# A change to a kernel

A Trainium2 kernel in Tile. Each change is traced through the code before it is run; then its result is given, and at the end why.

## The inputs

From the reference program:

~~~python
D_MODEL = 1024
BATCH = 1
SEQ = 512
DEPTH = 1
HEAD_DIM = 64
DIFF_HEADS = 8
DIFF_VDIM = 2 * HEAD_DIM
NSA_HEADS = 16
NSA_GROUPS = 4
NSA_HPG = NSA_HEADS // NSA_GROUPS
CMP_BLOCK = 32
CMP_STRIDE = 16
CMP_HIDDEN = 256
SEL_BLOCK = 64
SEL_TOP = 16
WINDOW = 512
FORCED_SCORE = 1e4
D_FF = 4 * D_MODEL
ROPE_THETA = 10000.0
EPS = 1e-6
Q_BLOCK = 128
DIFF_QK = DIFF_HEADS * 2 * HEAD_DIM
DIFF_V = DIFF_HEADS * DIFF_VDIM
NSA_Q = NSA_HEADS * HEAD_DIM
NSA_KV = NSA_GROUPS * HEAD_DIM
NSA_GATE = NSA_HEADS * 3
MERGE_GATE = 2 * D_MODEL
COLUMN_SPLITS = (DIFF_QK, DIFF_QK, DIFF_V, NSA_Q, NSA_KV, NSA_KV, NSA_KV, NSA_KV, NSA_KV, NSA_KV, NSA_GATE, MERGE_GATE)
D_IN = DIFF_QK * 2 + DIFF_V + NSA_Q + 6 * NSA_KV + NSA_GATE + MERGE_GATE
DEPTH_2 = 2
N_HEADS_A = D_MODEL // HEAD_DIM
WIDTH_A = N_HEADS_A * HEAD_DIM
N_Q_HEADS_B = D_MODEL // HEAD_DIM
N_KV_HEADS_B = 4
GROUP_B = N_Q_HEADS_B // N_KV_HEADS_B
WIDTH_B = N_Q_HEADS_B * HEAD_DIM
WINDOW_2 = 128
def setup_inputs(seed=0):
    out = dict(first_inputs(seed))
    for name, value in second_inputs(seed + 1).items():
        if name != "x":
            out[name + "_2"] = value
    return out
def setup_inputs(seed=0):
    import zlib
    import numpy as np
    out = dict(_drawn_inputs(seed))
    spreads = {}
    factors = {'ln_mix_g': 3.172,
     'diff_q_norm_g': 5.131,
     'diff_k_norm_g': 6.444,
     'diff_lambda_q1': 8.0,
     'diff_lambda_k2': 3.293,
     'diff_subln_g': 5.649,
     'nsa_q_norm_g': 8.0,
     'nsa_k_norm_g': 8.0,
     'cmp_pos_k': 8.0,
     'cmp_pos_v': 3.539,
     'ln_mlp_g': 3.121,
     'norm_a_g_2': 8.0,
     'b_forget_2': 8.0,
     'qnorm_a_g_2': 8.0,
     'knorm_a_g_2': 8.0,
     'kv_norm_g_2': 8.0,
     'knorm_b_g_2': 8.0,
     'norm_b_g_2': 8.0,
     'qnorm_b_g_2': 8.0,
     'sinks_2': 55.136}
    for name, (base, spread) in spreads.items():
        noise = np.random.default_rng([zlib.crc32(name.encode()), seed]).standard_normal(out[name].shape)
        drawn = base * np.exp(spread * noise) if base else spread * noise
        out[name] = __import__('jax').numpy.asarray(drawn.astype(out[name].dtype))
    for name, factor in factors.items():
        out[name] = (out[name] * factor).astype(out[name].dtype)
    return out
~~~

## The kernel

This version passes the check below. Parts that the changes do not touch are left out, as marked.

~~~python
import math
from contextlib import ExitStack
import numpy as np
import concourse.bass as bass
import concourse.tile as tile
from concourse import mybir
from concourse._compat import with_exitstack
F32 = mybir.dt.float32
F32R = mybir.dt.float32r
I32 = mybir.dt.int32
AF = mybir.ActivationFunctionType
ALU = mybir.AluOpType
AX = mybir.AxisListType
P = 128
S = 512
D = 1024
NT = 4
EPS = 1e-6
BIG = 1e30
def _const_layout():
    off, cur = {}, 0
    for name, n in (("ident", 128), ("mc", 512), ("mcmp", 128), ("cos", 128), ("sin", 128),
                    ("cosc", 32), ("sinc", 32), ("ms", 256), ("invf", 8), ("u", 512)):
        off[name] = (cur, n)
        cur += n
    return off, cur
# ... lines 27 to 55 left out
def two_pi_parts(n=7, bits=8):
# ... lines 57 to 59 left out
    for _ in range(n):
# ... lines 61 to 63 left out
        out.append(float(v))
# ... lines 65 to 67 left out
class Pipe:
    def __init__(self):
        self.units = []
    def push(self, *stages):
        self.units.append(stages)
        n = len(self.units) - 1
        for k in range(max(0, n - 5), n + 1):
            if n - k < len(self.units[k]) and self.units[k][n - k] is not None:
                self.units[k][n - k]()
class Net:
    def __init__(self, ctx, tc, a, cst, out):
# ... lines 79 to 81 left out
        self.cp = ctx.enter_context(tc.tile_pool(name="cp", bufs=1))
        self.sp = ctx.enter_context(tc.tile_pool(name="sp", bufs=1))
        self.pp = ctx.enter_context(tc.tile_pool(name="pp", bufs=1, space=psum))
        self.dp = ctx.enter_context(tc.tile_pool(name="dp", bufs=1, space=bass.MemoryType.DRAM))
        self.n = 0
        self.wn = 0
        self.cst_dram = cst
        self.c_off, _ = _const_layout()
        w = self.c_off["cos"][0]
        ct = self.cp.tile([P, w], F32, name="consts")
# ... lines 92 to 94 left out
        self.mhalf = self.cp.tile([P, 16], F32, name="mhalf")
        nc.gpsimd.memset(self.mhalf, -0.5)
    BUFS = dict(fa=4, yb=4, v8=2, q4=3, wh=4, wr=2, xk=4, pc=1, T3=3, T2=3, T1=3, T0=3, p0=1, p1=2, st=4, sg=3,
                nw=4, oy=3, tab=4, sm=8, sa=16, sd=16)
    POOL = (1, 2)
    PBUFS = dict(dn=3, s=2, tp=2, pv=1)
    def t(self, tag, shape, dt=F32):
        self.n += 1
        return self.sp.tile(shape, dt, tag=tag, name=f"{tag}_{self.n}", bufs=self.BUFS[tag])
    def ps(self, tag, shape):
        self.n += 1
        return self.pp.tile(shape, F32, tag=tag, name=f"ps{tag}_{self.n}", bufs=self.PBUFS[tag])
    def const(self, tag, first, last):
        o, (p, n) = self.c_off[first][0], self.c_off[last]
# ... lines 109 to 120 left out
    def split(self, hi, lo, x, eng=None):
        self.nc.scalar.copy(hi, x)
        (eng or self.nc.vector).tensor_sub(lo, x, hi.bitcast(F32))
    def split_scaled(self, hi, lo, x, s):
        self.nc.scalar.mul(hi, x, s)
        self.nc.vector.scalar_tensor_tensor(lo, x, s, hi.bitcast(F32), op0=ALU.mult, op1=ALU.subtract)
    def weights(self, w, nk, cols, gain=None, k0=0):
        nc = self.nc
        n = sum(c[1] for c in cols)
        per = 4 if n <= 256 else 3
        res = []
        for k in range(0, nk, per):
            m = min(per, nk - k)
            raw = self.t("wr", [P, m, n])
            o = 0
            for c0, cn in cols:
                nc.sync.dma_start(
                    raw[:, :, o:o + cn],
                    w[(k0 + k) * P:(k0 + k + m) * P, c0:c0 + cn].rearrange("(c p) n -> p c n", p=P))
                o += cn
            step = 2 if n <= 256 else 1
            for i0 in range(0, m, step):
# ... lines 143 to 155 stand in the diff
        nc = self.nc
        (lh, ll), (rh, rl) = left, right
        nc.tensor.matmul(ps, lh, rh, start=start, stop=False)
        nc.tensor.matmul(ps, lh, rl, start=False, stop=False)
        nc.tensor.matmul(ps, ll, rh, start=False, stop=stop)
    def dense_tok(self, x, w, n, evac, single=False):
        nk = sum(len(u) for u in w)
        cut = lambda v, t: tuple(a[:, t * P:(t + 1) * P] for a in v)
        if single:
            for t in range(NT):
                ps = self.ps("dn", [P, 1, n])
                k = 0
                for u in w:
                    for wk in u:
                        self.mm3(ps[:, 0], cut(x[k], t), wk, k == 0, k == nk - 1)
                        k += 1
                evac(ps, t, 1)
            return
        per = 2 if n <= 256 else 1
        pss = [self.ps("dn" if i < 3 else "s", [P, per, n]) for i in range(NT // per)]
        k0 = 0
        for u in w:
            last = k0 + len(u) == nk
            for t in range(NT):
                for i, wk in enumerate(u):
                    self.mm3(pss[t // per][:, t % per], cut(x[k0 + i], t), wk, k0 + i == 0 and t % per == 0,
                             last and i == len(u) - 1 and t % per == per - 1)
                if last and t % per == per - 1:
                    evac(pss[t // per], t - per + 1, per)
            k0 += len(u)
    def dense_feat(self, x, w, m, evac, halves=False):
        nk = sum(len(u) for u in w)
        cut = lambda v, j: tuple(a[:, j * P:(j + 1) * P] for a in v)
        pss = [self.ps("dn", [P, S]) for _ in range(m)]
        if halves:
            for h in range(2):
                for j in range(m):
                    k = 0
                    for u in w:
                        for wk in u:
                            self.mm3(pss[j][:, h * 256:(h + 1) * 256], cut(wk, j),
                                     tuple(v[:, h * 256:(h + 1) * 256] for v in x[k]), k == 0, k == nk - 1)
# ... lines 198 to 201 left out
        k0 = 0
        for u in w:
            last = k0 + len(u) == nk
            for j in range(m):
                for i, wk in enumerate(u):
                    self.mm3(pss[j], cut(wk, j), x[k0 + i], k0 + i == 0, last and i == len(u) - 1)
                if last:
                    evac(j, pss[j])
            k0 += len(u)
    def rstd(self, ss, n, w, eps=None, tag="sd"):
        nc = self.nc
        v = self.sm(w, tag=tag)
        if eps is None:
            nc.gpsimd.tensor_scalar(v, ss, 1.0 / n, EPS, op0=ALU.mult, op1=ALU.add)
        else:
            nc.vector.scalar_tensor_tensor(v, ss, 1.0 / n, eps, op0=ALU.mult, op1=ALU.add)
# ... lines 218 to 220 left out
    def feat_tiles(self, tag):
        tl = [[self.t(tag, [P, 4, S], F32R) for _ in range(2)] for _ in range(2)]
# ... lines 223 to 227 left out
    def norm_tile(self, tl, t, x, ss, g):
        nc = self.nc
        r = self.rstd(ss, D, 1)
        for h in range(2):
            y = self.t("nw", [P, 512])
            xs = x[:, h * 512:(h + 1) * 512]
            if g is None:
# ... lines 235 to 237 left out
            ps = self.ps("tp", [P, 4, P])
            for c in range(4):
                nc.tensor.transpose(ps[:, c], y[:, c * P:(c + 1) * P], self.ident)
            self.split(tl[0][h][:, :, t * P:(t + 1) * P], tl[1][h][:, :, t * P:(t + 1) * P], ps)
    def gain_row(self, ap):
        g = self.t("p0", [P, D])
        self.nc.sync.dma_start(g, ap.partition_broadcast(P))
        return g
    def rope_tab(self, gvec, scale, cos, sin, nt):
        nc = self.nc
        tab = self.t("tab", [P, 2, nt, 64]) if nt > 1 else self.cp.tile([P, 2, nt, 64], F32, name="tabc")
        g = self.sm(64)
        nc.gpsimd.tensor_scalar(g, gvec, scale, None, op0=ALU.mult)
        gn = self.sm(64)
        nc.gpsimd.tensor_scalar(gn, gvec, -scale, None, op0=ALU.mult)
# ... lines 253 to 260 left out
    def head_norm(self, ps, nh):
# ... lines 262 to 266 left out
        nc.vector.tensor_reduce(ss, sq, axis=AX.X, op=ALU.add)
        return v, self.rstd(ss, 64, nh), sq
    def qk_rope(self, ps, tab, t0, nt, dst):
        nc = self.nc
        v, r, sq = self.head_norm(ps.rearrange("p t n -> p (t n)"), nt * 4)
        y = self.t("nw", [P, nt, 4, 64])
        nc.vector.tensor_tensor(y.rearrange("p t h d -> p (t h) d"), v,
                                r.unsqueeze(2).to_broadcast([P, nt * 4, 64]), op=ALU.mult)
        c = tab[:, 0, t0:t0 + nt].unsqueeze(2).to_broadcast([P, nt, 4, 64])
        s = tab[:, 1, t0:t0 + nt].unsqueeze(2).to_broadcast([P, nt, 4, 64])
        u = sq.rearrange("p (t h) d -> p t h d", h=4)
        nc.vector.tensor_tensor(u[:, :, :, 0:32], y[:, :, :, 32:64], s[:, :, :, 0:32], op=ALU.mult)
        nc.vector.tensor_tensor(u[:, :, :, 32:64], y[:, :, :, 0:32], s[:, :, :, 32:64], op=ALU.mult)
        nc.vector.tensor_tensor(y, y, c, op=ALU.mult)
        if isinstance(dst, list):
            for i in range(2):
                nc.vector.tensor_tensor(dst[i], y[:, :, 2 * i:2 * i + 2], u[:, :, 2 * i:2 * i + 2], op=ALU.add)
            return
        nc.vector.tensor_tensor(dst.rearrange("p t (h d) -> p t h d", d=64), y, u, op=ALU.add)
    def q_stacks(self, src, gain=None, tag="st"):
        nc = self.nc
        ps = self.ps("tp", [P, S])
# ... lines 289 to 291 left out
        for h in range(2):
            st = self.t(tag, [P, S], F32R)
            a, b = slice(64 * h, 64 * h + 64), slice(64 - 64 * h, 128 - 64 * h)
            if gain is None:
                nc.scalar.copy(st[a], ps[a])
                nc.vector.tensor_sub(st[b], ps[a], st[a].bitcast(F32))
            else:
                nc.scalar.mul(st[a], ps[a], gain[a])
                nc.vector.scalar_tensor_tensor(st[b], ps[a], gain[a], st[a].bitcast(F32),
                                               op0=ALU.mult, op1=ALU.subtract)
            out.append(st)
        return out
    def k_stacks(self, src):
        nc = self.nc
        ps = self.ps("tp", [P, S])
# ... lines 307 to 309 left out
        for h in range(2):
            xk = self.t("xk", [P, 2, S], F32R)
            a, b = slice(64 * h, 64 * h + 64), slice(64 - 64 * h, 128 - 64 * h)
            self.split(xk[a, 0], xk[a, 1], ps[a])
            nc.sync.dma_start(xk[b].bitcast(F32), xk[a].bitcast(F32))
            out.append((xk[:, 0], xk[:, 1]))
# ... lines 316 to 320 left out
    def score_tile(self, t, q, k, e, st, extra=None):
# ... lines 322 to 324 left out
        ps = self.ps("s", [P, S])
        qt = q[:, t * P:(t + 1) * P]
        nc.tensor.matmul(ps[:, :n], qt, kh[:, :n], start=True, stop=False)
        nc.tensor.matmul(ps[:, :n], qt, kl[:, :n], start=False, stop=(extra is None))
        if extra is not None:
            fq, fk = extra
            nc.tensor.matmul(ps[:, :n], fq[:, t * P:(t + 1) * P], fk[:, :n], start=False, stop=True)
        nc.vector.tensor_tensor_reduce(e, ps[:, :n], self.c["mc"][:, S - n:], 1.0, 3e38,
                                       ALU.add, ALU.min, st[:, t:t + 1])
        nc.scalar.activation(e, e, AF.Exp, bias=st[:, t:t + 1], scale=-1.0, accum_out=st[:, 4 + t:5 + t])
# ... lines 335 to 340 left out
    def p_transposed(self, e):
        nc = self.nc
        res = []
        for js in ((0,), (1,), (2, 3)):
            n = sum(4 - j for j in js) * P
            ps = self.ps("tp", [P, S])
            o = 0
            at = []
            for j in js:
                at.append((o, (4 - j) * P))
# ... lines 351 to 353 left out
            pt = self.t("p0" if js == (0,) else "p1", [P, 2, n], F32R)
            self.split(pt[:, 0], pt[:, 1], ps[:, :n])
            res += [(pt[:, 0, a:a + w], pt[:, 1, a:a + w]) for a, w in at]
        return res
    def pv(self, ov, pt, vs, start, stop):
# ... lines 359 to 368 left out
    def recip_rows(self, st, gate=None, extra=None):
# ... lines 370 to 372 left out
        if gate is not None:
            nc.vector.tensor_tensor(r, r, gate, op=ALU.mult)
        return r
    def load_x(self):
        x = self.a["x"]
        xs = []
        for i in range(2):
            xt = self.t("v8", [P, 2, D])
            for j in range(2):
                self.nc.sync.dma_start(xt[:, j], x[0, (2 * i + j) * P:(2 * i + j + 1) * P, :])
                xs.append(xt[:, j])
        return xs
    def norm_all(self, xs, g):
        tl, x = self.feat_tiles("fa")
        for t in range(NT):
# ... lines 388 to 391 left out
            self.nc.vector.tensor_tensor(s1, ss[:, 0:1], ss[:, 1:2], op=ALU.add)
            self.norm_tile(tl, t, xs[t], s1, g)
        return x
    def sigm2(self, ps):
        th = self.t("nw", [P, S])
        self.nc.scalar.activation(th, ps, AF.Tanh, scale=0.5)
        return th
    def diff_setup(self):
# ... lines 400 to 405 left out
        nc.vector.tensor_tensor(pr[:, 1], lv[:, 2], lv[:, 3], op=ALU.mult)
        d = self.sm(2)
        nc.vector.tensor_reduce(d, pr, axis=AX.X, op=ALU.add)
        e = self.sm(2)
        nc.scalar.activation(e, d, AF.Exp)
        lam_init = 0.8 - 0.6 * math.exp(-0.3 * 0)
        nl = self.cp.tile([P, 1], F32, name="neglam")
        nc.vector.tensor_tensor(nl, e[:, 1:2], e[:, 0:1], op=ALU.subtract)
        nc.vector.tensor_scalar(nl, nl, -lam_init, None, op0=ALU.add)
        self.neglam = nl
        sg = self.cp.tile([P, 1], F32, name="subln")
        nc.scalar.dma_start(sg, a["diff_subln_g"][0].rearrange("(p o) -> p o", o=1))
# ... lines 418 to 430 stand in the diff
            wt = self.weights(w, 8, [(2048 + 256 * p, 256)])
            self.dense_tok(self.h, wt, 256, lambda ps, t0, nt: self.split(
                vs[:, t0:t0 + nt, :, 0, :], vs[:, t0:t0 + nt, :, 1, :],
                ps.rearrange("p t (h e) -> p t h e", e=128)))
        return qk, r, (lambda: part(1, 1024), lambda: part(0, 0), part_v)
    def diff_unit(self, qk, vs, hh, dst):
        nc = self.nc
        w = {}
        def stacks():
            w["q"] = self.q_stacks(lambda t: qk[0][:, t, hh * 128:(hh + 1) * 128])
            w["k"] = self.k_stacks(lambda t: qk[1][:, t, hh * 128:(hh + 1) * 128])
        def softmax():
# ... lines 443 to 445 left out
            for t in range(NT - 1, -1, -1):
# ... lines 447 to 452 left out
                nc.vector.scalar_tensor_tensor(e0[t], e1, c, e0[t], op0=ALU.mult, op1=ALU.add)
            w["e"], w["s"] = e0, s0
        def values():
            pt = self.p_transposed(w["e"])
            o = self.t("oy", [P, NT, 128])
            for tp in range(2):
                po = self.ps("pv", [P, 2, 2, 128])
# ... lines 460 to 473 left out
            nc.vector.tensor_reduce(ss, sq, axis=AX.X, op=ALU.add)
# ... lines 475 to 480 left out
        def finish():
            ps = self.ps("tp", [P, S])
            for t in range(NT):
                nc.tensor.transpose(ps[:, t * P:(t + 1) * P], w["o"][:, t], self.ident)
            hi, lo = dst()
            self.split_scaled(hi, lo, ps, self.subln)
        return stacks, softmax, values, finish
    def y_store(self, tag, small=()):
        tiles = {}
# ... lines 490 to 499 left out
        return get
    def nsa_cmp_in(self, i):
        nc = self.nc
        if i == 0:
            self.kcvc = self.dram("kcvc", [S, 512])
        kc = self.kcvc
        wt = self.weights(self.a["w_in"][0], 8, [(4096 + 256 * i, 256)])
        def ev(ps, t0, nt):
            s = self.t("nw", [P, nt, 256])
            nc.scalar.copy(s, ps)
            nc.sync.dma_start(
# ... lines 511 to 531 stand in the diff
        vs = self.t("v8", [P, NT, 4, 2, 64], F32R)
        wt = self.weights(w, 8, [(c0, 256)], gain=gain)
        self.dense_tok(x or self.h, wt, 256, lambda ps, t0, nt: self.split(
            vs[:, t0:t0 + nt, :, 0, :], vs[:, t0:t0 + nt, :, 1, :],
            ps.rearrange("p t (h e) -> p t h e", e=64)))
        return vs
    def compress(self, i, pos, w1, w2):
        nc = self.nc
        kbs = []
        for half in range(2):
            kb = self.t("xk", [P, 16, 64])
            nc.gpsimd.memset(kb, 0.0)
            for g in range(4):
                src = self.kcvc[16 * half:, 256 * i + g * 64:256 * i + g * 64 + 64]
                nc.sync.dma_start(kb[g * 32:g * 32 + 31],
                                  bass.AP(src.tensor, src.offset, [[16 * 512, 31], [512, 16], [1, 64]]))
            kbs.append(kb.rearrange("p l d -> p (l d)"))
        pn = self.t("sg", [P, 128])
        nc.sync.dma_start(pn[:16], pos.rearrange("(a b) d -> a (b d)", b=2))
        pp = self.ps("tp", [P, S])
# ... lines 552 to 570 stand in the diff
        nc.vector.tensor_tensor(u, u, ps, op=ALU.mult)
# ... lines 572 to 578 stand in the diff
        tp = self.ps("tp", [P, 2, P])
        for c in range(2):
            nc.tensor.transpose(tp[:, c], u[:, c * P:(c + 1) * P], self.ident)
        w2r = self.t("sg", [P, 2, 64])
        nc.sync.dma_start(w2r, w2.rearrange("(c p) d -> p c d", p=P))
        w2s = self.t("sg", [P, 2, 2, 64], F32R)
        self.split(w2s[:, 0], w2s[:, 1], w2r)
        return tp, w2s
    def compress_k(self, uw):
        nc = self.nc
# ... lines 589 to 595 stand in the diff
        nc.scalar.copy(y[:, 0], ps)
        ss = self.sm(1)
        nc.scalar.activation(y[:, 1], y[:, 0], AF.Square, accum_out=ss)
        r = self.rstd(ss, 64, 1)
        nc.vector.tensor_scalar(y[:, 0], y[:, 0], r, None, op0=ALU.mult)
        tab = self.ntabc
        nc.vector.tensor_tensor(y[:, 2, 0:32], y[:, 0, 32:64], tab[:, 1, 0, 0:32], op=ALU.mult)
        nc.vector.tensor_tensor(y[:, 2, 32:64], y[:, 0, 0:32], tab[:, 1, 0, 32:64], op=ALU.mult)
        nc.vector.tensor_tensor(y[:, 0], y[:, 0], tab[:, 0, 0], op=ALU.mult)
        nc.vector.tensor_tensor(y[:, 0], y[:, 0], y[:, 2], op=ALU.add)
        return y[:, 0]
    def compress_k_stack(self, y):
        nc = self.nc
        kps = self.ps("tp", [P, P])
        nc.tensor.transpose(kps[:64], y, self.ident)
        kc = self.cp.tile([P, 2, P], F32R, name="kcmp")
        self.split(kc[:64, 0], kc[:64, 1], kps[:64])
        nc.sync.dma_start(kc[64:].bitcast(F32), kc[:64].bitcast(F32))
        self.kcmp = kc
# ... lines 615 to 621 stand in the diff
            src = hv[:, c].unsqueeze(2).to_broadcast([P, 4, 4, 32])
            self.split(hr[0][:, c], hr[1][:, c], src)
        for g in range(4):
            for k in range(2):
                self.mm3(ps[:, g], tuple(v[:, k, g].rearrange("p a b -> p (a b)") for v in hr),
                         (w2s[:, 0, k], w2s[:, 1, k]), k == 0, k == 1)
        self.split(vc[:, :, 0], vc[:, :, 1], ps)
        self.vcmp = vc
    def nsa_q(self, g):
        nq = self.t("q4", [P, NT, 256])
        wt = self.weights(self.a["w_in"][0], 8, [(3072 + 256 * g, 256)])
        self.dense_tok(self.h, wt, 256, lambda ps, t0, nt: self.qk_rope(
            ps, self.ntab[0], t0, nt, nq[:, t0:t0 + nt]))
        return nq
    def nsa_group(self, g, nq, ystore):
        nc = self.nc
        w = {"q": [None] * 4}
        gv = self.ng.rearrange("p t (h c) -> p t h c", c=3)
        def queries(p):
            w["q"][2 * p:2 * p + 2] = self.q_stacks(lambda t: nq[:, t, p * 128:(p + 1) * 128], tag=("st", "sg")[p])
        def keys():
            w["k"] = self.k_stacks(lambda t: self.nk[g // 2][:, t, g % 2].rearrange("p b d -> p (b d)"))
            queries(0)
        def cmp_scores():
# ... lines 646 to 654 left out
            nc.vector.tensor_tensor(tt, sc, mb, op=ALU.add)
# ... lines 656 to 661 left out
            nc.scalar.activation(t3, t3, AF.Exp, scale=-1.0)
            l = self.sm(16, tag="sa")
            nc.vector.tensor_reduce(l, t3, axis=AX.X, op=ALU.add)
# ... lines 665 to 670 left out
        def cmp_probs():
            tp = self.ps("tp", [P, S])
            for t in range(NT):
                nc.tensor.transpose(tp[:, t * P:(t + 1) * P], w["t"][:, t].rearrange("p h n -> p (h n)"), self.ident)
            pc = self.t("pc", [P, 2, S], F32R)
            self.split(pc[:, 0], pc[:, 1], tp)
            w["p"] = pc
        def unit(hh, b):
            def softmax():
                e, st = self.etiles(), self.sm(8, tag="sa")
                self.scores(w["q"][hh], w["k"][b], e, st)
                self.scale_rows(e, self.recip_rows(st, gate=gv[:, :, 4 * g + hh, 1 + b]))
                w[hh, b] = e
            def values():
                pt = self.p_transposed(w.pop((hh, b)))
                h = hh % 2
                if b == 0:
                    if h == 0:
                        w["y"] = self.t("oy", [P, S])
                    w["o"] = self.ps("pv", [P, S])
                ov = w["o"]
                self.pv(ov, pt, lambda j: self.nvs[b][:, j, g].rearrange("p c d -> p (c d)"), b == 0, False)
# ... lines 693 to 699 left out
                if h == 1:
                    hi, lo = ystore(2 * g + hh // 2)
                    self.split(hi, lo, w["y"])
            return softmax, values
        return keys, lambda: queries(1), cmp_scores, cmp_probs, [unit(hh, b) for hh in range(4) for b in range(2)]
    def block1_mix(self):
# ... lines 706 to 716 left out
        self.dtab = [self.rope_tab(vec["diff_q_norm_g"], -0.125, cos, sin, NT),
# ... lines 718 to 722 left out
        def diff(p, hh):
            qk, vs, _ = pairs[p]
            pipe.push(*self.diff_unit(qk, vs, hh, lambda: yd(2 * p + hh)))
# ... lines 726 to 731 left out
            q()
            diff(p, 1)
            v()
        diff(3, 0)
        self.nsa_cmp_in(0)
        diff(3, 1)
        self.nsa_setup()
        cst = self.const("tab", "cos", "sinc")
        cos, sin = cst["cos"], cst["sin"]
        self.ntab = [self.rope_tab(vec["nsa_q_norm_g"], -0.125, cos, sin, NT),
                     self.rope_tab(vec[1], 1.0, cos, sin, NT),
                     self.rope_tab(vec[2], 1.0, cos, sin, NT)]
# ... lines 744 to 760 stand in the diff
        def proj_diff(c):
            wp = self.weights(a["w_proj_diff"][0], 8, [(256 * c, 256)])
            def ev_p(j, ps):
                s = self.t("nw", [P, S])
                nc.scalar.copy(s, ps)
                nc.sync.dma_start(pd[2 * c + j], s)
            self.dense_feat(ydl, wp, 2, ev_p)
# ... lines 768 to 785 stand in the diff
                    last()
                last = values
                if g < 3:
                    if i == 0:
                        nxt = self.nsa_group(g + 1, nq, yn)
                    if i == 4:
                        nxt[0]()
                    if i == 5:
                        nxt[1]()
                    if i == 7:
# ... lines 796 to 805 stand in the diff
            wp = self.weights(a["w_proj_nsa"][0], 8, [(256 * c, 256)])
            def ev(j, ps):
                k = 2 * c + j
                th = [self.t("nw", [P, S]) for _ in range(2)]
                for i in range(2):
                    nc.sync.dma_start(th[i], ths[i][k])
                pr = self.t("nw", [P, S])
                nc.sync.dma_start(pr, pd[k])
                nc.vector.scalar_tensor_tensor(pr, th[0], 1.0, pr, op0=ALU.add, op1=ALU.mult)
                nc.vector.scalar_tensor_tensor(th[1], th[1], 1.0, ps, op0=ALU.add, op1=ALU.mult)
                th = th[1]
                nc.vector.tensor_tensor(th, th, pr, op=ALU.add)
                self.split_scaled(mt[k][0], mt[k][1], th, 0.5)
            self.dense_feat(ynl, wp, 2, ev)
        return mt
    def out_res(self, mt, w, res_src, evac_last, tags=("v8", "v8"), cut=8):
        nc = self.nc
        r = {}
        def part(k0, k1):
            if k0 == 0:
                r["x"] = x = []
                for tag in tags:
                    for _ in range(1 if tag == "v8" else 2):
                        xt = self.t(tag, [P, 2 if tag == "v8" else 1, D])
                        for j in range(xt.shape[1]):
                            nc.sync.dma_start(xt[:, j], res_src(len(x)))
                            x.append((xt, j))
                r["ss"] = self.sm(16)
            ss = r["ss"]
            xl = [mt(k) for k in range(k0, k1)]
            for c in range(4):
                wt = self.weights(w, k1 - k0, [(256 * c, 256)], k0=k0)
                def ev(ps, t0, nt):
                    cols = slice(256 * c, 256 * c + 256)
                    xt, j = r["x"][t0]
                    if xt.shape[1] == nt or nt == 1:
                        nc.vector.tensor_add(xt[:, j:j + nt, cols], xt[:, j:j + nt, cols], ps)
                    else:
                        for i in range(nt):
                            v = r["x"][t0 + i][0][:, 0, cols]
                            nc.vector.tensor_add(v, v, ps[:, i])
                    if k1 < 8:
                        return
                    for i in range(nt):
                        t = t0 + i
                        xt, j = r["x"][t]
                        if evac_last is None:
                            nc.sync.dma_start(self.out[0, t * P:(t + 1) * P, cols], xt[:, j, cols])
                            continue
                        self.sumsq(xt[:, j, cols], ss[:, t * 4 + c:t * 4 + c + 1])
                        if c == 3:
                            s1 = self.sm(1)
                            nc.vector.tensor_reduce(s1, ss[:, t * 4:t * 4 + 4], axis=AX.X, op=ALU.add)
                            evac_last(t, xt[:, j], s1)
                self.dense_tok(xl, wt, 256, ev, single=(c == 3 and k1 == 8))
# ... lines 861 to 864 left out
    def mlp(self, h, xt, evac_last):
        nc, a = self.nc, self.a
        ss = self.sm(16)
        for qt in range(4):
            act = self.y_store("fa", range(4, 8) if qt % 2 == 0 else range(4))
            for c in range(4):
                wt = self.weights(a["w_mlp_up"][0], 8, [(1024 * qt + 256 * c, 256)])
                def ev(j, ps):
                    hi, lo = act(2 * c + j)
                    r = self.t("nw", [P, S])
                    nc.scalar.activation(r, ps, AF.Relu)
                    nc.vector.tensor_tensor(r, r, ps, op=ALU.mult)
                    self.wn += 1
                    self.split(hi, lo, r, self.nc.gpsimd if self.wn % self.POOL[1] < self.POOL[0] else None)
                self.dense_feat(h, wt, 2, ev, halves=(qt == 0 and c == 0))
            al = [act(k) for k in range(8)]
            for c in range(4):
                wt = self.weights(a["w_mlp_down"][0], 8, [(256 * c, 256)], k0=8 * qt)
                def ev(ps, t0, nt):
                    xv, j = xt[t0]
                    x = xv[:, j:j + nt, 256 * c:256 * c + 256]
                    nc.vector.tensor_add(x, x, ps)
                    if qt < 3:
                        return
                    for i in range(nt):
                        t = t0 + i
                        self.sumsq(x[:, i], ss[:, t * 4 + c:t * 4 + c + 1])
                        if c == 3:
                            s1 = self.sm(1)
                            nc.vector.tensor_reduce(s1, ss[:, t * 4:t * 4 + 4], axis=AX.X, op=ALU.add)
                            evac_last(t, xt[t][0][:, xt[t][1]], s1)
                self.dense_tok(al, wt, 256, ev, single=(qt == 3 and c == 3))
    def fox_inproj(self, gi, fl):
        nc, a = self.nc, self.a
        w = a["w_in_a_2"][0]
        qk, r = [None, None], {}
        def part(i, c0):
            qk[i] = self.t("q4", [P, NT, 256])
            cols = [(c0 + 256 * gi, 256)]
            f = gi == 0 and i == 1
            if f:
                cols.append((3072, 16))
            def ev(ps, t0, nt):
                if f:
                    nc.vector.tensor_tensor(fl[:, t0], ps[:, 0, 256:272], self.bf, op=ALU.add)
                if nt == 1:
                    src = ps[:, 0, 0:256]
                else:
                    src = ps.rearrange("p t n -> p (t n)")
                v, r, sq = self.head_norm(src, nt * 4)
                nc.vector.tensor_tensor(qk[i][:, t0:t0 + nt].rearrange("p t (h d) -> p (t h) d", d=64), v,
                                        r.unsqueeze(2).to_broadcast([P, nt * 4, 64]), op=ALU.mult)
            wt = self.weights(w, 8, cols)
            self.dense_tok(self.h, wt, sum(c[1] for c in cols), ev)
        def part_v():
            r["v"] = self.v_inproj(w, 2048 + 256 * gi)
        return qk, r, (lambda: part(1, 1024), lambda: part(0, 0), part_v)
    def fox_decay(self, fl):
        nc = self.nc
        u = self.const("p0", "u", "u")["u"]
# ... lines 925 to 929 left out
        nc.scalar.activation(e, ab, AF.Exp, scale=-1.0)
        u1 = self.sm(W)
        nc.vector.tensor_scalar(u1, e, 1.0, None, op0=ALU.add)
# ... lines 933 to 935 left out
        nc.vector.scalar_tensor_tensor(d, u1, -1.0, e, op0=ALU.add, op1=ALU.subtract)
# ... lines 937 to 941 left out
        ps = self.ps("tp", [P, S])
# ... lines 943 to 963 left out
    def fox_units(self, gi, qk, vs, sg, ystore):
        nc = self.nc
        w = {}
        def unit(hh):
            p, h = hh // 2, hh % 2
            def stacks():
# ... lines 970 to 976 left out
                w["q", p] = self.q_stacks(lambda t: qk[0][:, t, p * 128:(p + 1) * 128], gain=self.gqk)
                w["k", p] = self.k_stacks(lambda t: qk[1][:, t, p * 128:(p + 1) * 128])
# ... lines 979 to 985 left out
            def values():
# ... lines 987 to 990 left out
                ov = self.ps("pv", [P, S])
                self.pv(ov, pt, lambda j: vs["v"][:, j, hh].rearrange("p c d -> p (c d)"), True, True)
                self.o_merge(y, ov, h)
                if h == 1:
                    nc.vector.tensor_tensor(y, y, sg[p], op=ALU.mult)
                    hi, lo = ystore(2 * gi + p)
                    self.split_scaled(hi, lo, y, 0.5)
            return (stacks if h == 0 else None), softmax, values
        return [unit(hh) for hh in range(4)]
    def gate_chunks(self, x, w, c0, res, gain=None):
        nc = self.nc
        wt = self.weights(w, 8, [(c0, 256)], gain=gain)
        def ev(j, ps):
            g = self.t("sg", [P, S])
            nc.scalar.activation(g, ps, AF.Tanh, scale=0.5)
            nc.vector.scalar_tensor_tensor(g, g, 1.0, ps, op0=ALU.add, op1=ALU.mult)
            res.append(g)
        self.dense_feat(x, wt, 2, ev)
    def fox(self, res_src, evac_last):
        nc, a = self.nc, self.a
        self.bf = self.vec("bforget", a["b_forget_2"][0])
        gq = self.cp.tile([P, 2], F32, name="foxg")
# ... lines 1013 to 1015 left out
        gqk = self.cp.tile([P, 1], F32, name="foxgqk")
        nc.vector.scalar_tensor_tensor(gqk, gq[:, 0:1], -0.125, gq[:, 1:2], op0=ALU.mult, op1=ALU.mult)
        self.gqk = gqk
        fl = self.cp.tile([P, NT, 16], F32, name="fl")
# ... lines 1020 to 1022 left out
        sgs = [[] for _ in range(4)]
# ... lines 1024 to 1026 left out
        gate = lambda g: self.gate_chunks(self.h, a["w_in_a_2"][0], 3088 + 256 * g, sgs[g])
# ... lines 1028 to 1033 left out
        for g in range(4):
            gate(g)
# ... lines 1036 to 1051 left out
    def rope2_setup(self):
# ... lines 1053 to 1064 left out
        for big in (4096.0, 1.0):
            k = self.sm(W)
            nc.vector.tensor_scalar(k, ang, 1.0 / (2 * math.pi * big), magic, op0=ALU.mult, op1=ALU.add)
            nc.vector.tensor_scalar(k, k, -magic, None, op0=ALU.add)
            for c in parts:
                nc.vector.scalar_tensor_tensor(ang, k, -c * big, ang, op0=ALU.mult, op1=ALU.add)
# ... lines 1071 to 1075 left out
        nc.scalar.activation(cos, ang, AF.Sin, scale=0.5)
        nc.vector.scalar_tensor_tensor(cos, cos, -2.0, cos, op0=ALU.mult, op1=ALU.mult)
        nc.vector.tensor_scalar(cos, cos, 1.0, None, op0=ALU.add)
# ... lines 1079 to 1081 left out
        for nme, gsrc, sc in (("q", a["qnorm_b_g_2"][0], -0.125), ("k", a["knorm_b_g_2"], 1.0)):
# ... lines 1083 to 1086 left out
            b = lambda lo, hi: g[:, lo:hi].unsqueeze(1).to_broadcast([P, NT, hi - lo])
# ... lines 1088 to 1092 left out
            res.append((tc_, ts_))
        self.tab2 = res
    def qk_rope2(self, ps, tab, t0, nt, dst):
# ... lines 1096 to 1100 left out
        bc = lambda tb, lo, hi: tb[:, t0:t0 + nt, lo:hi].unsqueeze(2).to_broadcast([P, nt, 4, hi - lo])
# ... lines 1102 to 1106 left out
        nc.vector.tensor_tensor(d[:, :, :, 0:16], d[:, :, :, 0:16], u, op=ALU.add)
    def swa_setup(self):
# ... lines 1109 to 1112 left out
        self.nsink = self.cp.tile([P, 16], F32, name="nsink")
        nc.vector.tensor_scalar(self.nsink, self.sink, -1.0, None, op0=ALU.mult)
        gk = self.cp.tile([P, 8], F32, name="gkv")
        nc.sync.dma_start(gk, a["kv_norm_g_2"].rearrange("(c p) -> p c", p=P))
        gb = self.cp.tile([P, 8], F32, name="gb")
        nc.sync.dma_start(gb, a["norm_b_g_2"][0].rearrange("(c p) -> p c", p=P))
        self.gkv, self.gb = gk, gb
    def swa_units(self, gi, q, kv, sg, ystore):
# ... lines 1121 to 1123 left out
        def unit(hh):
# ... lines 1125 to 1132 left out
            def softmax():
# ... lines 1134 to 1137 left out
                for t in range(NT):
                    k0 = max(0, t - 1) * P
                    n = (t + 1) * P - k0
                    ps = self.ps("s", [P, S])
                    qt = w["q", p][h][:, t * P:(t + 1) * P]
                    nc.tensor.matmul(ps[:, :n], qt, kh[:, k0:k0 + n], start=True, stop=False)
                    nc.tensor.matmul(ps[:, :n], qt, kl[:, k0:k0 + n], start=False, stop=True)
                    nc.vector.tensor_tensor_reduce(e[t], ps[:, :n], self.c["ms"][:, 256 - n:], 1.0,
                                                   self.nsink[:, hd:hd + 1], ALU.add, ALU.min, st[:, t:t + 1])
                    nc.scalar.activation(e[t], e[t], AF.Exp, bias=st[:, t:t + 1], scale=-1.0,
# ... lines 1148 to 1150 left out
                nc.vector.tensor_tensor(es, es, st[:, 4:8], op=ALU.add)
# ... lines 1152 to 1155 left out
            def values():
# ... lines 1157 to 1161 left out
                for js in ((0, 1), (2, 3)):
                    n = sum(2 if j < 3 else 1 for j in js) * P
                    ps = self.ps("tp", [P, S])
                    o = 0
                    at = []
                    for j in js:
# ... lines 1168 to 1173 left out
                        at.append((o, m))
                        o += m
                    pt = self.t("p0" if n == 512 else "p1", [P, 2, n], F32R)
                    self.split(pt[:, 0], pt[:, 1], ps[:, :n])
                    pts += [(pt[:, 0, o_:o_ + w_], pt[:, 1, o_:o_ + w_]) for o_, w_ in at]
                ov = self.ps("pv", [P, S])
# ... lines 1180 to 1185 left out
                if h == 1:
                    nc.vector.tensor_tensor(y, y, sg[p], op=ALU.mult)
                    hi, lo = ystore(2 * gi + p)
                    self.split_scaled(hi, lo, y, 0.5)
            return (stacks if h == 0 else None), softmax, values
        return [unit(hh) for hh in range(4)]
    def swa(self, res_src):
# ... lines 1193 to 1195 left out
        wt = self.weights(a["w_kv_2"], 8, [(0, 256)], gain=self.gkv)
        self.dense_tok(self.h, wt, 256, lambda ps, t0, nt: self.qk_rope2(
            ps, self.tab2[1], t0, nt, kk[:, t0:t0 + nt]), single=True)
        vs = self.v_inproj(a["w_kv_2"], 256, gain=self.gkv)
        ys = self.y_store("fa")
        out = self.out_res(ys, a["w_out_b_2"][0], res_src, None, tags=("v8", "q4"), cut=6)
        qs = [[] for _ in range(4)]
        def inq(gi):
            q = self.t("q4", [P, NT, 256])
            qs[gi].append(q)
            wt = self.weights(w, 8, [(256 * gi, 256)], gain=self.gb)
            self.dense_tok(self.h, wt, 256, lambda ps, t0, nt: self.qk_rope2(
                ps, self.tab2[0], t0, nt, q[:, t0:t0 + nt]))
        sgs = [[] for _ in range(4)]
        pipe = Pipe()
        inq(0)
        for g in range(4):
            units = self.swa_units(g, qs[g], (kk, vs), sgs[g], ys)
            pipe.push(*units[0])
            self.gate_chunks(self.h, w, 1024 + 256 * g, sgs[g], gain=self.gb)
# ... lines 1216 to 1264 left out
~~~

## The check

Each version is built for the chip and then run in the instruction-level simulator with its race detector on. The run must end, and the outputs must be finite and agree with the reference within bounds. A version can fail by a data race, a semaphore race, a deadlock, NaN or inf, wrong values, a read of memory that it has not written, or a refusal by the build. The simulator fills memory that was never written with NaN and refuses most reads of bytes that still belong to an earlier tile. Tile gives a tile its slot at its first write; tiles of one tag take their slots in the order in which the code first writes them, while other ready work may be reordered; a deadlock over slots is found when the kernel is built.

## Change 1, to the kernel above

~~~diff
--- before.py
+++ after.py
@@ -143,13 +143,12 @@
                 i1 = min(i0 + step, m)
                 u = self.t("wh", [P, 2, i1 - i0, n], F32R)
                 hi, lo, r = u[:, 0], u[:, 1], raw[:, i0:i1]
-                if gain is None:
-                    self.wn += 1
-                    self.split(hi, lo, r, self.nc.gpsimd if self.wn % self.POOL[1] < self.POOL[0] else None)
-                else:
+                if gain is not None:
                     for i in range(i1 - i0):
                         g = gain[:, k0 + k + i0 + i:k0 + k + i0 + i + 1]
-                        self.split_scaled(hi[:, i], lo[:, i], r[:, i], g)
+                        nc.gpsimd.tensor_scalar(r[:, i], r[:, i], g, 1.0, op0=ALU.mult, op1=ALU.mult)
+                self.wn += 1
+                self.split(hi, lo, r, nc.gpsimd if self.wn % self.POOL[1] < self.POOL[0] else None)
                 res.append([(hi[:, i], lo[:, i]) for i in range(i1 - i0)])
         return res
     def mm3(self, ps, left, right, start, stop):
@@ -418,13 +417,24 @@
         nc.vector.tensor_scalar(sg, sg, 1.0 - lam_init, None, op0=ALU.mult)
         self.subln = sg
     def diff_inproj(self, p):
+        nc = self.nc
         w = self.a["w_in"][0]
         qk, r = [None, None], {}
         def part(i, c0):
             qk[i] = self.t("q4", [P, NT, 256])
-            wt = self.weights(w, 8, [(c0 + 256 * p, 256)])
-            self.dense_tok(self.h, wt, 256, lambda ps, t0, nt: self.qk_rope(
-                ps, self.dtab[i], t0, nt, qk[i][:, t0:t0 + nt]))
+            cols = [(c0 + 256 * p, 256)]
+            first = p == 0 and i == 1
+            if first:
+                self.ng = ng = self.cp.tile([P, NT, 48], F32, name="ng")
+                cols.append((5632, 48))
+            wt = self.weights(w, 8, cols)
+            def ev(ps, t0, nt):
+                if first:
+                    v = ng[:, t0:t0 + nt]
+                    nc.scalar.activation(v, ps[:, :, 256:304], AF.Tanh, scale=0.5)
+                    nc.vector.tensor_scalar(v, v, 0.5, 0.5, op0=ALU.mult, op1=ALU.add)
+                self.qk_rope(ps[:, :, 0:256], self.dtab[i], t0, nt, qk[i][:, t0:t0 + nt])
+            self.dense_tok(self.h, wt, sum(c[1] for c in cols), ev)
         def part_v():
             vs = self.t("v8", [P, NT, 2, 2, 128], F32R)
             r["v"] = vs
@@ -511,21 +521,12 @@
                 kc[t0 * P:(t0 + nt) * P, 256 * i:256 * i + 256].rearrange("(t p) n -> p t n", p=P), s)
         self.dense_tok(self.h, wt, 256, ev)
     def nsa_setup(self):
-        self.ng = self.cp.tile([P, NT, 48], F32, name="ng")
         self.nk = [self.t("q4", [P, NT, 2, 2, 64]) for _ in range(2)]
         self.nvs = []
-    def nsa_kv(self, i):
-        nc, ng = self.nc, self.ng
-        w = self.a["w_in"][0]
-        c0 = (4608, 5120)[i]
-        cols = [(c0, 256)] + ([(5632, 48)] if i == 0 else [])
-        wt = self.weights(w, 8, cols)
-        def ev(ps, t0, nt):
-            if i == 0:
-                nc.scalar.activation(ng[:, t0:t0 + nt], ps[:, :, 256:304], AF.Tanh, scale=0.5)
-                nc.vector.tensor_scalar(ng[:, t0:t0 + nt], ng[:, t0:t0 + nt], 0.5, 0.5, op0=ALU.mult, op1=ALU.add)
-            self.qk_rope(ps[:, :, 0:256], self.ntab[1 + i], t0, nt, [v[:, t0:t0 + nt, :, i] for v in self.nk])
-        self.dense_tok(self.h, wt, sum(c[1] for c in cols), ev)
+    def nsa_k(self, i):
+        wt = self.weights(self.a["w_in"][0], 8, [((4608, 5120)[i], 256)])
+        self.dense_tok(self.h, wt, 256, lambda ps, t0, nt: self.qk_rope(
+            ps, self.ntab[1 + i], t0, nt, [v[:, t0:t0 + nt, :, i] for v in self.nk]))
     def nsa_v(self, i):
         self.nvs.append(self.v_inproj(self.a["w_in"][0], (4864, 5376)[i]))
     def v_inproj(self, w, c0, gain=None, x=None):
@@ -552,19 +553,21 @@
         nc.tensor.transpose(pp[:, :16], pn[:16], self.ident[:16, :16])
         pT = self.sm(16)
         nc.scalar.copy(pT, pp[:, :16])
-        wt = self.weights(w1, 16, [(0, 256)])
-        ps = self.ps("dn", [P, 256])
+        ps = self.ps("pv", [P, 256])
         for b in range(4):
+            wt = self.weights(w1, 4, [(0, 256)], k0=4 * b)
             tp = self.ps("tp", [P, 4, P])
             for c in range(4):
                 k = (b * 4 + c) % 8
                 nc.tensor.transpose(tp[:, c], kbs[b // 2][:, k * P:(k + 1) * P], self.ident)
             y = self.t("sg", [P, 4, P])
             nc.vector.tensor_tensor(y, tp, pT[:, b * 4:b * 4 + 4].unsqueeze(2).to_broadcast([P, 4, P]), op=ALU.add)
-            bt = self.t("p0", [P, 2, 4, P], F32R)
+            bt = self.t(("p0", "pc")[b % 2], [P, 2, 4, P], F32R)
             self.split(bt[:, 0], bt[:, 1], y)
             for c in range(4):
-                self.mm3(ps, (bt[:, 0, c], bt[:, 1, c]), wt[2 * b + c // 2][c % 2], b == 0 and c == 0, b == 3 and c == 3)
+                self.mm3(ps, (bt[:, 0, c], bt[:, 1, c]), wt[c // 2][c % 2], b == 0 and c == 0, b == 3 and c == 3)
+            if b % 2 == 0:
+                yield
         u = self.t("sg", [P, 256])
         nc.scalar.activation(u, ps, AF.Square)
         nc.vector.tensor_scalar(u, u, 0.044715, 1.0, op0=ALU.mult, op1=ALU.add)
@@ -572,7 +575,7 @@
         nc.scalar.activation(u, u, AF.Tanh, scale=math.sqrt(2.0 / math.pi))
         nc.vector.scalar_tensor_tensor(u, u, 1.0, ps, op0=ALU.add, op1=ALU.mult)
         nc.vector.tensor_scalar(u, u, 0.5, None, op0=ALU.mult)
-        return u, w2
+        yield u, w2
     def compress_hidden(self, uw):
         nc = self.nc
         u, w2 = uw
@@ -589,7 +592,7 @@
         tp, w2s = self.compress_hidden(uw)
         hs = self.t("sg", [P, 2, 2, P], F32R)
         self.split(hs[:, 0], hs[:, 1], tp)
-        ps = self.ps("dn", [P, 64])
+        ps = self.ps("pv", [P, 64])
         for k in range(2):
             self.mm3(ps, (hs[:, 0, k], hs[:, 1, k]), (w2s[:, 0, k], w2s[:, 1, k]), k == 0, k == 1)
         y = self.t("sg", [P, 4, 64])
@@ -615,7 +618,7 @@
     def compress_v(self, uw):
         tp, w2s = self.compress_hidden(uw)
         vc = self.t("tab", [P, 4, 2, 64], F32R)
-        ps = self.ps("dn", [P, 4, 64])
+        ps = self.ps("pv", [P, 4, 64])
         hv = tp.rearrange("p c (g n) -> p c g n", n=32)
         hr = [self.t("xk", [P, 2, 4, 4, 32], F32R) for _ in range(2)]
         for c in range(2):
@@ -744,17 +747,24 @@
         self.ntabc = self.rope_tab(vec[0], 1.0, cst["cosc"], cst["sinc"], 1)
         self.nsa_cmp_in(1)
         pipe.push()
-        self.nsa_kv(0)
+        self.nsa_k(0)
         pipe.push()
         self.nsa_v(0)
         pipe.push()
         ck = self.compress(0, a["cmp_pos_k"][0], a["cmp_k_w1"][0], a["cmp_k_w2"][0])
-        self.nsa_kv(1)
-        y = self.compress_k(ck)
         cv = self.compress(1, a["cmp_pos_v"][0], a["cmp_v_w1"][0], a["cmp_v_w2"][0])
+        next(ck)
+        self.nsa_k(1)
+        next(ck)
+        self.nsa_v(1)
+        uk = next(ck)
+        next(cv)
+        nq = self.nsa_q(0)
+        y = self.compress_k(uk)
+        next(cv)
+        uv = next(cv)
         self.compress_k_stack(y)
-        self.nsa_v(1)
-        self.compress_v(cv)
+        self.compress_v(uv)
         pd = self.dram("pdiff", [8, P, S])
         ths = [self.dram("gate0", [8, P, S]), self.dram("gate1", [8, P, S])]
         ydl = [yd(k) for k in range(8)]
@@ -768,18 +778,18 @@
         def gate(i, c):
             wg = self.weights(a["w_in"][0], 8, [(5680 + 1024 * i + 256 * c, 256)])
             self.dense_feat(self.h, wg, 2, lambda j, ps: nc.sync.dma_start(ths[i][2 * c + j], self.sigm2(ps)))
-        nq = self.nsa_q(0)
         yn = self.y_store("yb")
-        for c in range(4):
-            proj_diff(c)
         cur = self.nsa_group(0, nq, yn)
-        for f in cur[:4]:
+        for f in cur[:3]:
             f()
+        nq = self.nsa_q(1)
+        cur[3]()
         last = None
+        fill = [lambda c=c: proj_diff(c) for c in range(4)] + [lambda i=i, c=c: gate(i, c) for c in range(4) for i in range(2)]
+        fill[4:4] = []
+        rate = [2, 1, 1, 0] + [1, 0] * 14
         for g in range(4):
             nxt = None
-            if g < 3:
-                nq = self.nsa_q(g + 1)
             for i, (softmax, values) in enumerate(cur[4]):
                 softmax()
                 if last is not None:
@@ -796,10 +806,15 @@
                         nxt[2]()
                 if i == 0 and g > 0:
                     cur[3]()
+                if i == 6 and g < 2:
+                    nq = self.nsa_q(g + 2)
+                for _ in range(rate[8 * g + i]):
+                    if fill:
+                        fill.pop(0)()
             cur = nxt
-            gate(0, g)
-            gate(1, g)
         last()
+        for f in fill:
+            f()
         tl, mt = self.feat_tiles("fa")
         ynl = [yn(k) for k in range(8)]
         for c in range(4):
~~~

### Trace

1. Hunks in order.
 - `weights`: the gain is now applied in place on `raw` (tag `wr`) by `nc.gpsimd.tensor_scalar`; all weights then go through `split`, alternating GpSimd and Vector.
 - `diff_inproj`: `ng` (pool `cp`) and the 48 gate columns join pair 0's part 1; n becomes 304, using PSUM `dn` and `s`.
 - `nsa_setup`, `nsa_k`: `ng` leaves; key columns are 256 wide.
 - `compress`: becomes a generator; weights load per b; PSUM moves from `dn` to `pv`; `bt` alternates `p0` and `pc`; yields after b=0 and b=2, then yields `u, w2`.
 - `compress_k`, `compress_v`: PSUM moves from `dn` to `pv`.
 - `block1_mix`: ck and cv interleave with `nsa_k(1)`, `nsa_v(1)`, `nsa_q(0)`; group queries move; `proj_diff` and `gate` go to a `fill` list.

2. `weights`. `raw[:, i0:i1]` is filled by DMA, scaled by GpSimd with `g` as [P, 1], then read by `nc.scalar.copy(hi, x)` and the subtract. All operands are SBUF tiles, so GpSimd's ban on PSUM does not apply here. The write then read of `raw` is visible to the dependency tracking. With n=256, `r[:, i]` is [P, 256], and the gain column runs 0..7. The value is w*g before the split, as before up to rounding. Nothing fails here.

3. `diff_inproj`, p=0, i=1. n=304 gives per=3 in `weights`: raw is 3*304 = 912 words, under the 1024 of a 4x256 tile. `dense_tok` uses per=1: three `dn` tiles and one `s`, each 304 of 512 columns. `ps[:, :, 256:304]` is [P, 1, 48], matching `ng[:, t0:t0+nt]`. All four t are written before any group reads `self.ng`. Is the weight layout consistent? Units of one k each; `dense_tok` sums `len(u)`, so nk=8. Sound.

4. `compress` yields, counted by hand. First `next`: kbs, `pn`, `pT`, b=0 with its matmuls into `ps`, then a yield. Second: b=1, b=2, a yield. Third: b=3, `u`, and the final yield. Weights: `k0=4*b`, 4 k-tiles, per=4, step=2, so `wt[c // 2][c % 2]` covers c=0..3. The `bt` size is 2*4*128 = 1024 words, equal to the `pc` tile [P, 2, S]. Indices are right.

5. SBUF tag `xk`=4: ck's two kbs and cv's two fit. Tag `q4`=3: two `nk` tiles plus one `nq`; `nsa_q(1)` follows `cur[:3]`, whose `keys` and `queries(1)` are the readers of group 0's `nq`; `nsa_q(g + 2)` at i=6 follows `nxt[1]()` at i=5. No tile is overtaken.

6. PSUM tag `pv`: `PBUFS = dict(dn=3, s=2, tp=2, pv=1)`, one slot. Banks: 3+2+2+1 = 8, all in use, and a PSUM tile is padded to a bank. Who holds `pv` and when?
 - `next(ck)` at b=0 first writes ck's `ps`; it is read last by `nc.vector.scalar_tensor_tensor(u, u, 1.0, ps, ...)` in the third `next(ck)`, giving `uk`. It frees there.
 - `next(cv)` then runs cv's b=0, whose `self.mm3(ps, ..., b == 0 and c == 0, ...)` first writes cv's `ps`. That tile takes the slot.
 - `nq = self.nsa_q(0)` uses `dn`.
 - `y = self.compress_k(uk)` runs `ps = self.ps("pv", [P, 64])` and its `mm3`, a first write in the same tag.
 - Only afterwards come `next(cv)` (b=1, 2) and `uv = next(cv)` (b=3 and the last reads of cv's `ps`).

7. Question: can the scheduler finish cv ahead of the blocked `compress_k` matmul? Ready work of other tags may move, so this needs a dependency from cv's remainder back to `compress_k`. Tag `sg`, 3 slots, in code order: `uk`'s `u`, cv's `pn`, cv's b=0 `y`, then in `compress_k` `w2r`, `w2s`, `hs`, `y` [P, 4, 64], then cv's b=1 `y`, b=2 `y`, b=3 `y`, and cv's `u`.
 - `compress_k`'s `y` is first written by `nc.scalar.copy(y[:, 0], ps)`, which reads the `pv` tile that has no slot yet.
 - cv's b=1 `y`, `nc.vector.tensor_tensor(y, tp, pT...)`, is later in tag `sg`, so it cannot be first written before that.
 - cv's b=1..3 matmuls need `bt`, which is split from that `y`; cv's `ps` is released only after they and the `u` chain are done.
 The loop: compress_k's `ps` waits for cv's `ps`; cv's `ps` waits for cv's `y` at b=1; that waits for compress_k's `y`; that waits for compress_k's `ps`. It closes with no timing in it.

8. Could more `sg` slots break it? No: the order within the tag already binds. Was the old order free of this? Formerly `compress` and `compress_k` drew from `dn` and each `compress` ran through in one call, with `y = self.compress_k(ck)` before cv started, so no accumulator was open across another's first write.

9. `sg` elsewhere: `u` of ck held beside `pn` and b=0 `y` is three tiles, which fits. `compress_v` asks for `pv` after `uv`, when cv's accumulator is read; in order.

10. `sd`: `pT` is held over `nsa_k(1)` and `nsa_v(1)`, or over `nsa_q(0)` and `compress_k`. Part of the helpers is left out; the printed counts stay small against 16 slots.

11. `fill`: 12 entries; rates 2+1+1 take `proj_diff`, then ones take gates, and `for f in fill: f()` covers a remainder; all of `pd` and `ths` is written before the final loop reads them. The lambdas bind `c` and `i` as defaults.

12. Weighing: indices, shapes and gates come out right, so wrong values are not expected. The one certain fault is the single `pv` slot held open by cv's paused accumulation while `compress_k` asks for it, tied back through `sg`. It holds on every schedule and should appear when slots are assigned at build, before any value is computed. The forecast is a deadlock.

Verdict before the run: it deadlocks (chance of passing: 4 in 100).

### Result

The version deadlocked.

~~~text
DeadlockException: Deadlock detected!
Tile v8_1622_8587 (needed by I-8588, InstDMACopy from kernel.py::846) is waiting for a slot of tag 'v8' of pool 'sp' (bufs=2); all of that tag's slots are held by v8_645_3578, v8_697_3957.
Tile wh_766_4398 (needed by I-4399, InstTensorCopy from kernel.py::122) is waiting for a slot of tag 'wh' of pool 'sp' (bufs=4); all of that tag's slots are held by wh_754_4338, wh_755_4341, wh_760_4368, wh_761_4371.
Tile pspv_748_4316 (needed by I-4317, InstMatmult from kernel.py::157) is waiting for a slot of tag 'pv' of pool 'pp' (bufs=1); all of that tag's slots are held by pspv_718_4131.
Tile pstp_768_4404 (needed by I-4405, InstMatmult from kernel.py::562) is waiting for a slot of tag 'tp' of pool 'pp' (bufs=2); all of that tag's slots are held by pstp_756_4344, pstp_762_4374.
Tile wr_797_4574 (needed by I-4575, InstDMACopy from kernel.py::137) is waiting for a slot of tag 'wr' of pool 'sp' (bufs=2); all of that tag's slots are held by wr_765_4396, wr_794_4566.
If the tiles on a line above must be live at the same time, raise bufs= for their tag or give some of them another tag.
  line 1276, in kernel: with tile.TileContext(nc, **TCKW) as tc:
~~~

## Trying a fix

Steps 6 and 7 found this fault: tile pspv_748_4316, the accumulator of `compress_k`, waits for the one slot of tag `pv`, held by pspv_718_4131, the accumulator of cv. A repair must finish `compress_k` before cv first writes `pv`.

~~~diff
--- before.py
+++ after.py
@@ -759,7 +759,7 @@
         self.nsa_v(1)
         uk = next(ck)
+        y = self.compress_k(uk)
         next(cv)
         nq = self.nsa_q(0)
-        y = self.compress_k(uk)
         next(cv)
         uv = next(cv)
~~~

The `pv` order becomes ck, `compress_k`, cv, `compress_v`, each read out before the next needs the slot. The new risk is `y` of `compress_k`, held in `sg` until `compress_k_stack`: beside it cv needs at most `pn` and one `y`, or one `y` and `u`, so three slots suffice. Tag `yb` is likely safe, since all four `proj_diff` calls precede the first `yn` write. Left-out lines could hide a second fault, but a pass is expected. Chance of passing: 86 in 100.

The patched version passed the check.

The run confirms that finishing `compress_k` before cv first writes `pv` removes the deadlock, and that three `sg` slots suffice for this order. The patched version was not run on a chip. The patch cures the fault and keeps both generators; it gives up placing cv's b=0 and `nsa_q(0)` ahead of `compress_k`. Returning `compress_k`'s accumulator to `dn` is another place to mend, not run. So the sentence that a repair must finish `compress_k` before cv first writes `pv` was too strict: that order is needed only while the two accumulators share the one slot and the remainder of cv waits on `compress_k`. The `yb` remark rested partly on left-out lines.

## Why change 1 failed

The deciding rule comes from the check's text: tiles of one tag are first written in code order, so a paused computation cannot pass the blocked code when it still needs a later tile of a tag in which an earlier tile of the blocked code has its first write waiting on the blocked instruction. Here `sg` binds that way, and the one `pv` slot closes the loop. Before the change these accumulators drew from the three slots of `dn`, and each `compress` ran through in one call, so none was left open across another's first write.

On a chip. The build stops while the instructions are being ordered, so no program exists and nothing reaches a chip.

The trace in hindsight. The forecast of a deadlock was right. Steps 6 and 7 decided the case, and both hold. Recounted: 3+2+2+1 = 8 banks, 3*304 = 912 words, 2*4*128 = 1024 words, and 12 `fill` entries against rates summing to 4 + 14 = 18, so step 11's remainder is empty. Step 10 rested partly on left-out helpers. The passing run settles, for the check, the doubts about `ng`, the in-place gain and the `fill` order together, since those lines stand unchanged in the patched version; no run tested one of them alone.

To carry over. When a computation is split into a generator that pauses with a tile still in use, such as an open PSUM accumulator, check every first write of that tag before it resumes against the tag's slot count, and check whether the remainder waits, through data, a slot or the first-write order of a tag, on the blocked code.
